# A change to a kernel

A Trainium2 kernel in Tile. Each change is traced through the code before it is run; then its result is given, and at the end why.

## The inputs

From the reference program:

~~~python
D_MODEL = 1024
BATCH = 1
SEQ = 2048
DEPTH = 1
CHUNK = 64
RET_HEADS = 4
RET_HEAD_DIM = D_MODEL // 8
RET_WIDTH = RET_HEADS * RET_HEAD_DIM
POOL_WINDOWS = (2, 4, 8, 16)
POOL_GROUPS = len(POOL_WINDOWS)
POOL_GROUP_DIM = D_MODEL // 8
POOL_WIDTH = POOL_GROUPS * POOL_GROUP_DIM
MIX_WIDTH = RET_WIDTH + POOL_WIDTH
IN_WIDTH = 4 * RET_WIDTH + POOL_WIDTH
D_FF = ((8 * D_MODEL // 3 + 127) // 128) * 128
CONV_WIDTH = 3
ROPE_BASE = 10000.0
LN_EPS = 1e-5
RMS_EPS = 1e-6
DEEPNORM_ALPHA = (2.0 * DEPTH) ** 0.25
DEEPNORM_BETA = (8.0 * DEPTH) ** -0.25
kernel_name = "hybrid_retention_pool_convffn_deepnorm"
_drawn_inputs = setup_inputs
def setup_inputs(seed: int = 0) -> dict:
    key = jax.random.key(seed)
    ks = jax.random.split(key, 20)
    f32 = jnp.float32
    L = DEPTH
    x = jax.random.normal(ks[0], (BATCH, SEQ, D_MODEL), f32)
    sd = D_MODEL ** -0.5
    w_qk = jax.random.normal(ks[1], (L, D_MODEL, 2 * RET_WIDTH), f32) * sd
    w_v = jax.random.normal(ks[2], (L, D_MODEL, RET_WIDTH), f32) * sd * DEEPNORM_BETA
    w_g = jax.random.normal(ks[3], (L, D_MODEL, RET_WIDTH), f32) * sd
    w_p = jax.random.normal(ks[4], (L, D_MODEL, POOL_WIDTH), f32) * sd * DEEPNORM_BETA
    w_in = jnp.concatenate([w_qk, w_v, w_g, w_p], axis=-1)
    w_pool = jax.random.normal(ks[5], (L, POOL_GROUPS, POOL_GROUP_DIM, POOL_GROUP_DIM), f32) * POOL_GROUP_DIM ** -0.5
    pool_scale = 1.0 + 0.1 * jax.random.normal(ks[6], (L, POOL_WIDTH), f32)
    w_out = jax.random.normal(ks[7], (L, MIX_WIDTH, D_MODEL), f32) * MIX_WIDTH ** -0.5 * DEEPNORM_BETA
    ln1_g = 1.0 + 0.05 * jax.random.normal(ks[8], (L, D_MODEL), f32)
    ln1_b = 0.02 * jax.random.normal(ks[9], (L, D_MODEL), f32)
    w_up = jax.random.normal(ks[10], (L, D_MODEL, 2 * D_FF), f32) * sd * DEEPNORM_BETA
    conv_w = jax.random.normal(ks[11], (L, CONV_WIDTH, D_FF), f32) * CONV_WIDTH ** -0.5
    conv_b = 0.02 * jax.random.normal(ks[12], (L, D_FF), f32)
    w_down = jax.random.normal(ks[13], (L, D_FF, D_MODEL), f32) * D_FF ** -0.5 * DEEPNORM_BETA
    ln2_g = 1.0 + 0.05 * jax.random.normal(ks[14], (L, D_MODEL), f32)
    ln2_b = 0.02 * jax.random.normal(ks[15], (L, D_MODEL), f32)
    return {"x": x, "w_in": w_in, "w_pool": w_pool, "pool_scale": pool_scale, "w_out": w_out,
            "ln1_g": ln1_g, "ln1_b": ln1_b, "w_up": w_up, "conv_w": conv_w, "conv_b": conv_b,
            "w_down": w_down, "ln2_g": ln2_g, "ln2_b": ln2_b}
def setup_inputs(seed=0):
    import zlib
    import numpy as np
    out = dict(_drawn_inputs(seed))
    spreads = {}
    factors = {'pool_scale': 3.073, 'ln1_b': 2.852, 'conv_b': 8.0, 'ln2_b': 2.869}
    for name, (base, spread) in spreads.items():
        noise = np.random.default_rng([zlib.crc32(name.encode()), seed]).standard_normal(out[name].shape)
        drawn = base * np.exp(spread * noise) if base else spread * noise
        out[name] = __import__('jax').numpy.asarray(drawn.astype(out[name].dtype))
    for name, factor in factors.items():
        out[name] = (out[name] * factor).astype(out[name].dtype)
    return out
~~~

## The kernel

This version passes the check below. Parts that the changes do not touch are left out, as marked.

~~~python
import math
from contextlib import ExitStack
import numpy as np
import concourse.bass as bass
import concourse.tile as tile
from concourse import mybir
from concourse._compat import with_exitstack
from concourse.masks import make_identity
F32 = mybir.dt.float32
F32R = mybir.dt.float32r
AF = mybir.ActivationFunctionType
ALU = mybir.AluOpType
AX = mybir.AxisListType
P = 128
S = 2048
DM = 1024
H = 4
DFF = 2816
NF = DFF // P
KD = DM // P
KH = KD // 2
TB = 512
NB = S // TB
SB = 2 * TB
NSB = S // SB
NS = TB // P
L = 128
WINDOWS = (2, 4, 8, 16)
HALO = 16
# ... lines 30 to 34 left out
OUT_ORDER = (4, 5, 0, 1, 6, 7, 2, 3)
POOL_TILES = (0, 2)
V, Q, K, PL, G = 0, 4, 8, 12, 16
IN_PAIRS = ((V, V + 1), (V + 2, V + 3)) + tuple(
    pair for h in range(H) for pair in ((Q + h, K + h), (PL + h, G + h)))
OPERANDS = ("a11", "s2", "s1", "a12", "s3", "a22", "s4")
PRODUCTS = {
    "p1": ("a11", "b11", "y", True), "p6": ("s2", "t2", "z", False), "p5": ("s1", "t1", "w", True),
    "p2": ("a12", "b21", "y", False), "p7": ("s3", "t3", "z", False),
    "p4": ("a22", "t4", "z", False), "p3": ("s4", "b22", "w", False),
# ... lines 45 to 50 stand in the diff
    dram = ctx.enter_context(tc.tile_pool(name="dram", bufs=1, space=bass.MemoryType.DRAM))
    proj = dram.tile([5 * H, P, S], F32, name="proj")
    mixT = dram.tile([2 * H, P, S], F32, name="mixT")
    y1 = dram.tile([S, DM], F32, name="y1")
    x1T = dram.tile([NSB, 2, 2, P, KH, TB], F32, name="x1T")
    sums_in = dram.tile([NSB, 4, P, KH, TB], F32, name="sums_in")
    sums_up = dram.tile([NSB, 4, P, KH, TB], F32, name="sums_up")
# ... lines 58 to 64 stand in the diff
    def psums(ph):
        return lambda name, bufs: ph.enter_context(
            tc.tile_pool(name=name, bufs=bufs, reuse_waits="tile", space=bass.MemoryType.PSUM))
    def split(hi, lo, src):
        nc.scalar.copy(hi, src)
        nc.vector.tensor_tensor(lo, src, hi.bitcast(F32), ALU.subtract)
    def mm3(ps, l_hi, l_lo, r_hi, r_lo, start, stop, **kw):
        nc.tensor.matmul(ps, l_hi, r_hi, start=start, stop=False, **kw)
        nc.tensor.matmul(ps, l_hi, r_lo, start=False, stop=False, **kw)
        nc.tensor.matmul(ps, l_lo, r_hi, start=False, stop=stop, **kw)
    const = ctx.enter_context(tc.tile_pool(name="const", bufs=1))
    ident = const.tile([P, P], F32, name="ident")
    make_identity(nc, ident)
    neg_half = const.tile([P, 4], F32, name="neg_half")
    nc.gpsimd.memset(neg_half, -0.5)
    warm = const.tile([P, 4], F32, name="warm")
    nc.scalar.activation(warm, neg_half, AF.Sigmoid)
# ... lines 82 to 100 stand in the diff
        def sums(self, x):
            add = nc.vector.tensor_tensor
            add(x["a22"], x["a21"], x["a22"], ALU.add)
            add(x["a21"], x["a11"], x["a21"], ALU.subtract)
            add(x["a11"], x["a22"], x["a11"], ALU.subtract)
            add(x["a12"], x["a12"], x["a11"], ALU.subtract)
            return {"s1": x["a22"], "s2": x["a11"], "s3": x["a21"], "s4": x["a12"]}
        def sums_to_dram(self, sb, j):
            x = {n: self.load_x(sb, n, j) for n in ("a21", "a22", "a11", "a12")}
            for name, a in self.sums(x).items():
# ... lines 111 to 117 stand in the diff
            for name in OPERANDS:
# ... lines 119 to 140 stand in the diff
                r["t3"] = r["b12"]
                sub(r["t3"], r["b22"], r["b12"])
            elif name == "t4":
# ... lines 144 to 150 stand in the diff
                return w
            if i not in self.raw:
                self.load_w(i)
            self.sum_of_w(self.raw[i], PRODUCTS[p][1])
            split(w[:, 0, :], w[:, 1, :], self.raw[i][PRODUCTS[p][1]])
            nc.gpsimd.dma_start(kept, w.bitcast(F32))
# ... lines 157 to 172 stand in the diff
                    made.append(self.prepare(*stream[len(made)]))
                op, _, c, opens = PRODUCTS[p]
                ps, w, x = self.bank(i, c), made[at], self.ops[i // self.n_pairs][op]
                for j in range(KH):
                    k = slice(j * P, (j + 1) * P)
                    mm3(ps, w[:, 0, k], w[:, 1, k], x[:, 0, j, :], x[:, 1, j, :],
# ... lines 179 to 185 stand in the diff
                self.finish(i, p, ps)
    def row_stat_rstd(dst, var, n):
        nc.gpsimd.tensor_tensor(dst, var, neg_half[:, :n], ALU.pow)
    def load_gb(pool, g, b):
        out = []
        for src in (g, b):
            r = pool.tile([P, DM], F32, name="gb", bufs=2)
# ... lines 193 to 195 left out
    def stats(st, y, n):
        nc.vector.bn_stats(st[:, n, :], y[:, n * 512:(n + 1) * 512])
    def layernorm(wk, st, y, gb, pieces=1):
        mv = wk.tile([P, 2], F32, name="mv", bufs=2)
        nc.vector.bn_aggr(mv, st.rearrange("p a b -> p (a b)"))
        nc.vector.tensor_scalar_add(mv[:, 1:2], mv[:, 1:2], LN_EPS)
        rs = wk.tile([P, 1], F32, name="rs", bufs=2)
        row_stat_rstd(rs, mv[:, 1:2], 1)
        nc.vector.scalar_tensor_tensor(y, y, mv[:, 0:1], gb[0], ALU.subtract, ALU.mult)
        for i in range(pieces):
            c = slice(i * DM // pieces, (i + 1) * DM // pieces)
            nc.vector.scalar_tensor_tensor(y[:, c], y[:, c], rs, gb[1][:, c], ALU.mult, ALU.add)
# ... lines 208 to 221 stand in the diff
            for n in range(len(units) + 2):
                if n < len(units):
                    self.steps += [(self.prep, units[n])]
                if n >= 2:
                    self.steps += [(self.gated, units[n - 2])]
# ... lines 227 to 233 stand in the diff
                nc.sync.dma_start(dst, t[src])
        def emit(self, count, ready):
            while count > 0 and self.steps and ready(*self.steps[0][1]):
                f, (b, h) = self.steps.pop(0)
# ... lines 238 to 244 stand in the diff
            return x.unsqueeze(1).broadcast_to([P, NS, P])
        def at(self, b):
            return slice(b * TB, (b + 1) * TB)
        def rope(self, b, i, name):
            x, z = self.tile(name), self.tile("z")
# ... lines 250 to 284 stand in the diff
                                    self.over_blocks(self.qdec[:, h, :]), ALU.mult)
        def states(self, b, h):
            r, n_kv = self.r[b, h], NS if b < NB - 1 else NS - 1
            ps = self.ps()
            for s in range(n_kv):
                nc.tensor.matmul(ps[:, cols(s)], r["kd"][:, cols(s)], r["v"][:, cols(s)],
                                 start=True, stop=True)
            old = self.tile("old")
# ... lines 293 to 300 left out
                    nc.vector.scalar_tensor_tensor(after[s], r["before"][s], GAMMA_L[h],
                                                   ps[:, cols(s)], ALU.mult, ALU.add)
        def outputs(self, b, h):
            r = self.r[b, h]
            ps_o = self.ps()
            for s in range(NS):
                first = b == 0 and s == 0
                nc.tensor.matmul(ps_o[:, cols(s)], r["sc"][:, cols(s)], r["v"][:, cols(s)],
                                 start=True, stop=first)
# ... lines 310 to 324 stand in the diff
            sg = self.tile("sg")
            nc.sync.dma_start(sg, proj[G + h, :, self.at(b)])
            ps = self.ps()
            for s in range(NS):
                nc.tensor.transpose(ps[:, cols(s)], r["rn"][:, cols(s)], ident)
            nc.vector.tensor_tensor(sg, ps, sg, ALU.mult)
            nc.gpsimd.dma_start(mixT[h, :, self.at(b)], sg)
        def pooled(self, b, g):
            w, n = WINDOWS[g], HALO + TB
            pt = self.lp.tile([P, n], F32, name="pt")
# ... lines 335 to 339 left out
            cur, half = pt, 1
            while half < w:
                nxt = self.lp.tile([P, n], F32, name="pw", bufs=2)
# ... lines 343 to 345 left out
                cur, half = nxt, 2 * half
            if b == 0:
                nc.vector.tensor_tensor(cur[:, HALO:2 * HALO], cur[:, HALO:2 * HALO],
                                        self.edge[:, g, :], ALU.mult)
            nc.vector.scalar_tensor_tensor(pt[:, HALO:], cur[:, HALO:], 1.0 / w, pt[:, HALO:],
                                           ALU.mult, ALU.subtract)
# ... lines 352 to 358 stand in the diff
                if plus is None:
                    nc.scalar.copy(o, ps)
                else:
                    nc.vector.tensor_tensor(o, plus, ps, ALU.add)
                sb, col = i // len(IN_PAIRS), IN_PAIRS[i % len(IN_PAIRS)][which]
                if col >= G:
                    sg = wk.tile([P, TB], F32, name="sgm")
                    nc.scalar.activation(sg, o, AF.Sigmoid)
                    nc.vector.tensor_tensor(o, o, sg, ALU.mult)
                c = sb * SB + half * TB
                nc.gpsimd.dma_start(proj[col, :, c:c + TB], o)
            def finish(i, p, ps):
                if p in ("p6", "p5"):
                    kept[p] = wk.tile([P, TB], F32, name="kept" + p)
                    nc.scalar.copy(kept[p], ps)
                elif p == "p2":
                    out(i, 0, 0, ps)
                elif p == "p7":
                    out(i, 1, 1, ps, kept["p5"])
                elif p == "p4":
# ... lines 379 to 393 stand in the diff
                    raw = lp.tile([P, HALO + TB], F32, name="pw", bufs=2)[:, :TB]
                    nc.sync.dma_start(raw, t["w_pool_t"])
                    scale = lp.tile([P, 4], F32, name="pscale")
# ... lines 397 to 412 stand in the diff
                nc.scalar.copy(o, ps)
                nc.gpsimd.dma_start(w_pool_out[m, i, :, j, :], o)
            def ready(b, h):
                return b < 2 or here[0] >= n + 5 + 2 * h
            here, due = [0], [0.0]
# ... lines 418 to 434 stand in the diff
            st.run(hook)
    def stage_mix(light):
# ... lines 437 to 459 stand in the diff
                for s in range(NS):
                    y = big.tile([P, DM], F32, name="y", bufs=5)
                    nc.sync.dma_start(y, t["x"][b * TB + s * P:b * TB + (s + 1) * P, :])
                    ys.append(y)
                    sts.append(wk.tile([P, 2, 6], F32, name="st", bufs=2 * NS))
# ... lines 465 to 471 stand in the diff
                        x1 = wk.tile([P, KH, P], F32, name="x1")
                        nc.scalar.copy(x1, pt.rearrange("p (k i) -> p k i", k=KH))
                        nc.gpsimd.dma_start(x1T[b // 2, b % 2, kh][:, :, tok], x1)
                    nc.scalar.mul(y, y, ALPHA)
# ... lines 476 to 482 stand in the diff
                    if j < KD - 1:
                        return
                    y, c = ys[s], slice(n * 512, (n + 1) * 512)
                    nc.vector.scalar_tensor_tensor(y[:, c], y[:, c], ALPHA, ps, ALU.mult, ALU.add)
                    stats(sts[s], y, n)
                    if n == 1:
                        layernorm(wk, sts[s], y, gb)
# ... lines 490 to 503 left out
            for b in range(NB):
                at = [0]
# ... lines 506 to 515 left out
                            load_mix(b + 1, k)
            while later:
                later.pop(0)()
    def stage_up():
# ... lines 520 to 526 stand in the diff
                    nc.scalar.copy(kept[p], ps)
                elif p == "p2":
                    kept[i, "v0"] = ps
                elif p == "p7":
                    g = kept[i, "g"] = wk.tile([P, 2 + SB], F32, name="g", bufs=2)
                    nc.gpsimd.tensor_copy(g[:, :2], g_halo[:, f, :])
                    nc.vector.tensor_tensor(g[:, 2 + TB:], kept["p5"], ps, ALU.add)
                elif p == "p4":
                    kept[i, "v1"] = ps
                elif p == "p3":
                    g = kept[i, "g"]
# ... lines 538 to 544 stand in the diff
                                                   ALU.add)
                    nc.vector.scalar_tensor_tensor(z, g[:, 0:SB], conv[:, f, 0:1], z, ALU.mult,
                                                   ALU.add)
                    sg = wk.tile([P, SB], F32, name="sg3")
                    nc.scalar.activation(sg, z, AF.Sigmoid)
# ... lines 550 to 559 stand in the diff
                    st.sums_to_dram(1, i - 4)
                if i == NF - 1 and p == "p1":
                    st.load_ops(1)
            for j in range(KH):
                st.sums_to_dram(0, j)
            st.load_ops(0)
            st.run(hook)
    def stage_down():
# ... lines 568 to 645 stand in the diff
    stage_down()
def _tables():
    f32 = np.float32
    inv = (f32(10000.0) ** (-np.arange(0, P, 2, dtype=f32) / f32(P))).astype(f32)
# ... lines 650 to 653 left out
    scale = P ** -0.5
# ... lines 655 to 658 left out
    kdec = np.stack([scale * np.exp(g * (L - 1.0 - i)) for g in lg], axis=1)
# ... lines 660 to 669 left out
def _layout(a):
    def quarters(left, right):
        both = np.stack([left, right]).reshape(2, 2, KH, P, P)
        return both.transpose(1, 0, 3, 2, 4).reshape(4, P, KH * P)
    def moving(w):
        return w.reshape(-1, 2, P, w.shape[1] // 512, 512).transpose(3, 0, 2, 1, 4)
# ... lines 676 to 678 left out
    up = a["w_up"][0].reshape(DM, 2 * NF, P)
    x = a["x"][0]
    conv = np.concatenate([a["conv_w"][0], a["conv_b"]], axis=0)
    return {
# ... lines 683 to 691 stand in the diff
        "ln1_g": a["ln1_g"][0], "ln1_b": a["ln1_b"][0],
        "ln2_g": a["ln2_g"][0], "ln2_b": a["ln2_b"][0],
    }
def kernel(**inputs):
# ... lines 696 to 711 left out
~~~

## The check

Each version is built for the chip and then run in the instruction-level simulator with its race detector on. The run must end, and the outputs must be finite and agree with the reference within bounds. A version can fail by a data race, a semaphore race, a deadlock, NaN or inf, wrong values, a read of memory that it has not written, or a refusal by the build. The simulator fills memory that was never written with NaN and refuses most reads of bytes that still belong to an earlier tile. Tile gives a tile its slot at its first write; tiles of one tag take their slots in the order in which the code first writes them, while other ready work may be reordered; a deadlock over slots is found when the kernel is built. The race detector takes semaphore waits and drains, with what follows from them, as order. Queue order serves between TensorE's matmuls and transposes, except in the row-tile case below; on another engine it does not order a compute instruction's write after an earlier compute instruction's read, whatever the distance. It also counts as data races, when nothing orders them, two engines on one PSUM bank and 32-partition quadrant, reads included; two matmuls from different row tiles of one tiling mode into one bank and quadrant; and two Pool instructions in which different Q7 cores both read or both write the same 16 partitions, the cores being counted from each operand's start partition. A wait on an engine's compute instruction covers its earlier compute instructions. Most reads of SBUF or PSUM bytes last written under another tensor's name are refused, padding included.

## Change 1, to the kernel above

~~~diff
--- before.py
+++ after.py
@@ -45,6 +45,8 @@
 }
 NAMES = tuple(PRODUCTS)
 LOOK = 4
+FH = NF // 2
+UP_ORDER = tuple(f for j in range(FH) for f in (j, j + FH))
 @with_exitstack
 def hybrid_block(ctx: ExitStack, tc: tile.TileContext, t: dict):
     nc = tc.nc
@@ -58,7 +60,8 @@
     cut_in = dram.tile([len(IN_PAIRS), 7, P, 2, KH * P], F32, name="cut_in")
     cut_up = dram.tile([NF, 7, P, 2, KH * P], F32, name="cut_up")
     w_pool_out = dram.tile([2, KD // 2, P, 2, 512], F32, name="w_pool_out")
-    uT = dram.tile([NF, P, S], F32, name="uT")
+    u_ops = dram.tile([7, NSB, FH, P, TB], F32, name="u_ops")
+    w_sums = dram.tile([2, FH, P, TB], F32, name="w_sums")
     def pools(ph):
         return lambda name, bufs=1, **kw: ph.enter_context(
             tc.tile_pool(name=name, bufs=bufs, reuse_waits="tile", **kw))
@@ -82,19 +85,41 @@
     g_halo = const.tile([P, NF, 2], F32, name="g_halo")
     nc.gpsimd.memset(g_halo, 0.0)
     conv = const.tile([P, NF, 4], F32, name="conv")
+    psy = ctx.enter_context(tc.tile_pool(name="psy", bufs=2, space=bass.MemoryType.PSUM))
+    psx = [ctx.enter_context(tc.tile_pool(name=n, bufs=1, space=bass.MemoryType.PSUM))
+           for n in ("psz0", "psz1", "psw")]
+    aux = ctx.enter_context(tc.tile_pool(name="aux", bufs=3, space=bass.MemoryType.PSUM))
+    ps_pools = {"y": (psy, psy), "z": psx[:2], "w": (psx[2], psx[2])}
+    def rotating(options):
+        at = [0]
+        def new():
+            at[0] += 1
+            return options[(at[0] - 1) % len(options)]()
+        return new
+    def bank_of(pool, name):
+        return lambda: pool.tile([P, TB], F32, name=name)
+    y_bank, aux_bank = bank_of(psy, "psy"), bank_of(aux, "pl")
+    main_bank = rotating([y_bank, bank_of(psx[0], "psz"), y_bank, bank_of(psx[1], "psz"),
+                          bank_of(psx[2], "psw")])
+    eight_banks = rotating([y_bank, bank_of(psx[0], "psz"), y_bank, bank_of(psx[1], "psz"),
+                            bank_of(psx[2], "psw"), aux_bank, aux_bank, aux_bank])
+    ring = ctx.enter_context(tc.tile_pool(name="ring", bufs=6))
+    tmp = ctx.enter_context(tc.tile_pool(name="tmp", bufs=1))
+    def new_w():
+        return ring.tile([P, 2, KH * P], F32R, name="w")
+    def temporary(name):
+        return lambda: tmp.tile([P, TB], F32, name=name)
+    new_x = rotating([temporary(n) for n in ("xq", "xk", "z", "qd", "vt")])
+    new_raw = rotating([temporary(n) for n in ("v", "kd", "sc", "sg", "old", "sq", "rn")])
     class Seven:
-        def __init__(self, ph, src, sum_of, n_pairs, w_src, cut, finish, new_x, new_w):
+        def __init__(self, ph, src, sum_of, n_pairs, w_src, cut, finish, plain=None):
             self.src, self.sum_of, self.n_pairs, self.w_src = src, sum_of, n_pairs, w_src
-            self.cut, self.finish, self.new_x, self.new_w = cut, finish, new_x, new_w
-            pool, psum = pools(ph), psums(ph)
-            self.op_pool = pool("op")
-            self.w_pool = pool("wp", 6)
-            y, w = psum("psy", 2), psum("psw", 1)
-            self.ps = {"y": (y, y), "w": (w, w), "z": (psum("psz0", 1), psum("psz1", 1))}
+            self.cut, self.finish, self.plain = cut, finish, plain
+            self.op_pool = pools(ph)("op")
             self.ops = [{} for _ in range(NSB)]
             self.raw, self.banks = {}, {}
         def load_x(self, sb, name, j):
-            x = self.new_x()
+            x = new_x()
             nc.sync.dma_start(x, self.src[sb, int(name[1]) - 1, int(name[2]) - 1, :, j, :]
                               if name[0] == "a" else self.sum_of[sb, int(name[1]) - 1, :, j, :])
             return x
@@ -111,7 +136,8 @@
                 nc.gpsimd.dma_start(self.sum_of[sb, int(name[1]) - 1, :, j, :], a)
         def split_op(self, sb, name, j, x):
             if name not in self.ops[sb]:
-                self.ops[sb][name] = self.op_pool.tile([P, 2, KH, TB], F32R, name="op", bufs=7)
+                slot = "s4" if name == "a21" else name
+                self.ops[sb][name] = self.op_pool.tile([P, 2, KH, TB], F32R, name="op" + slot)
             o = self.ops[sb][name]
             split(o[:, 0, j, :], o[:, 1, j, :], x)
         def load_ops(self, sb):
@@ -119,22 +145,23 @@
                 for j in range(KH):
                     self.split_op(sb, name, j, self.load_x(sb, name, j))
         def first_ops(self, sb):
+            for name in ("a11", "a12", "a21", "a22"):
+                for j in range(KH):
+                    self.split_op(sb, name, j, self.load_x(sb, name, j))
             for j in range(KH):
-                x = {n: self.load_x(sb, n, j) for n in ("a11", "a21", "a22", "a12")}
-                for name in ("a11", "a22", "a12"):
-                    self.split_op(sb, name, j, x[name])
+                x = {n: self.load_x(sb, n, j) for n in ("a21", "a22", "a11", "a12")}
                 for name, a in self.sums(x).items():
                     self.split_op(sb, name, j, a)
         def load_w(self, i):
             r = {}
             for n, name in enumerate(("b11", "b12", "b21", "b22")):
-                r[name] = self.new_w()
+                r[name] = new_raw()
                 nc.sync.dma_start(r[name], self.w_src[i, n])
             self.raw[i] = r
         def sum_of_w(self, r, name):
             sub = lambda out, a, b: nc.vector.tensor_tensor(out, a, b, ALU.subtract)
             if name == "t2":
-                r["t1"], r["t2"] = r["b11"], self.new_w()
+                r["t1"], r["t2"] = r["b11"], new_raw()
                 sub(r["t1"], r["b12"], r["b11"])
                 sub(r["t2"], r["b22"], r["t1"])
             elif name == "t3":
@@ -144,7 +171,10 @@
                 r["t4"] = r["t2"]
                 sub(r["t4"], r["b21"], r["t2"])
         def prepare(self, i, p):
-            w = self.w_pool.tile([P, 2, KH * P], F32R, name="w")
+            w = new_w()
+            if i < 0:
+                split(w[:, 0, :], w[:, 1, :], self.raw[0][p])
+                return w
             kept = self.cut[i % self.n_pairs, NAMES.index(p)]
             if i >= self.n_pairs:
                 nc.sync.dma_start(w.bitcast(F32), kept)
@@ -157,16 +187,36 @@
             return w
         def bank(self, i, c):
             if (i, c) not in self.banks:
-                self.banks[i, c] = self.ps[c][i % 2].tile([P, TB], F32, name="ps" + c)
+                self.banks[i, c] = ps_pools[c][i % 2].tile([P, TB], F32, name="ps" + c)
             return self.banks[i, c]
+        def first_pair(self):
+            self.load_w(0)
+            w, x = {}, self.ops[0]
+            for n, (c, half, parts) in enumerate((
+                    ("y", 0, ("a11", "b11", "a12", "b21")), ("w", 0, ("a11", "b12", "a12", "b22")),
+                    ("y", 1, ("a21", "b11", "a22", "b21")), ("z", 1, ("a21", "b12", "a22", "b22")))):
+                ps = ps_pools[c][0].tile([P, TB], F32, name="ps" + c)
+                for m in range(2):
+                    op, name = parts[2 * m:2 * m + 2]
+                    if name not in w:
+                        w[name] = self.prepare(-1, name)
+                    for j in range(KH):
+                        k = slice(j * P, (j + 1) * P)
+                        mm3(ps, w[name][:, 0, k], w[name][:, 1, k], x[op][:, 0, j, :],
+                            x[op][:, 1, j, :], m == 0 and j == 0, m == 1 and j == KH - 1,
+                            skip_group_check=True)
+                self.plain(n % 2, half, ps)
         def run(self, hook):
             n = self.n_pairs * NSB
             stream = []
-            for i in range(n + 1):
+            first = 0 if self.plain is None else 1
+            for i in range(first, n + 1):
                 stream += [(i, "p1")] * (i < n)
-                stream += [(i - 1, "p4"), (i - 1, "p3")] * (i > 0)
+                stream += [(i - 1, "p4"), (i - 1, "p3")] * (i > first)
                 stream += [(i, "p6"), (i, "p5"), (i, "p2"), (i, "p7")] * (i < n)
             made = []
+            if first:
+                self.first_pair()
             for at, (i, p) in enumerate(stream):
                 hook(i, p)
                 while len(made) < min(at + 1 + LOOK, len(stream)):
@@ -179,7 +229,7 @@
                         opens and j == 0, j == KH - 1, skip_group_check=True)
                 if p == "p1":
                     z = self.bank(i, "z")
-                    if i < 2:
+                    if i < 3:
                         nc.tensor.matmul(z, w[:, 0, 0:P], x[:, 0, 0, :], start=True, stop=True,
                                          skip_group_check=True)
                     nc.scalar.copy(z, ps)
@@ -208,14 +258,14 @@
     def cols(s):
         return slice(s * P, (s + 1) * P)
     class Light:
-        def __init__(self, lp, ps):
-            self.lp, self.ps = lp, ps
+        def __init__(self, lp):
+            self.lp, self.ps = lp, aux_bank
             self.state = lp.tile([P, H, P], F32, name="state")
             self.dmask = lp.tile([P, H, P], F32, name="dmask")
             self.qdec = lp.tile([P, H, P], F32, name="qdec")
             self.kdec = lp.tile([P, H], F32, name="kdec")
             self.edge = lp.tile([P, 4, HALO], F32, name="edge")
-            self.r, self.cs = {}, {}
+            self.r, self.cs = {}, (None, None)
             units = [(b, h) for b in range(2) for h in range(H)]
             units += [(b, h) for h in range(H) for b in range(2, NB)]
             self.steps = []
@@ -227,7 +277,8 @@
                 if 1 <= n <= len(units):
                     self.steps += [(self.outputs, units[n - 1])]
                 if n < len(units):
-                    self.steps += [(f, units[n]) for f in (self.scores, self.pooled, self.states)]
+                    self.steps += [(f, units[n]) for f in (self.turned_v, self.turned_k, self.scores,
+                                                           self.pooled, self.states)]
         def constants(self):
             for dst, src in ((self.dmask, "dmask"), (self.qdec, "qdec"), (self.kdec, "kdec"),
                              (self.edge, "edge"), (conv, "conv")):
@@ -238,7 +289,7 @@
                 f(b, h)
                 count -= 1
         def tile(self, name):
-            return self.lp.tile([P, TB], F32, name=name)
+            return tmp.tile([P, TB], F32, name=name)
         def blk(self, x):
             return x.rearrange("p (s i) -> p s i", s=NS)
         def over_blocks(self, x):
@@ -250,35 +301,38 @@
             nc.sync.dma_start(x, proj[i, :, self.at(b)])
             nc.sync.dma_start(z[0:64, :], proj[i, 64:128, self.at(b)])
             nc.sync.dma_start(z[64:128, :], proj[i, 0:64, self.at(b)])
-            nc.vector.tensor_tensor(x, x, self.cs[b][:, 0, :], ALU.mult)
-            nc.vector.tensor_tensor(z, z, self.cs[b][:, 1, :], ALU.mult)
+            nc.vector.tensor_tensor(x, x, self.cs[1][:, 0, :], ALU.mult)
+            nc.vector.tensor_tensor(z, z, self.cs[1][:, 1, :], ALU.mult)
             nc.vector.tensor_tensor(x, x, z, ALU.add)
             return x
         def prep(self, b, h):
-            if b not in self.cs:
-                cs = self.cs[b] = self.lp.tile([P, 2, TB], F32, name="cs", bufs=2)
-                nc.sync.dma_start(cs, t["cos_sin"][:, :, self.at(b)])
-                if b == NB - 1:
-                    self.cs.pop(b - 2, None)
+            if self.cs[0] != b:
+                self.cs = b, self.lp.tile([P, 2, TB], F32, name="cs")
+                nc.sync.dma_start(self.cs[1], t["cos_sin"][:, :, self.at(b)])
             r = self.r[b, h] = {}
             vt = r["vt"] = self.tile("vt")
             nc.sync.dma_start(vt, proj[V + h, :, self.at(b)])
             r["k"] = self.rope(b, K + h, "xk")
             r["q"] = self.rope(b, Q + h, "xq")
+        def turned_v(self, b, h):
+            r, ps = self.r[b, h], self.ps()
+            for s in range(NS):
+                nc.tensor.transpose(ps[:, cols(s)], r["vt"][:, cols(s)], ident)
+            r["v"] = self.tile("v")
+            nc.scalar.copy(r["v"], ps)
+        def turned_k(self, b, h):
+            r, ps = self.r[b, h], self.ps()
+            for s in range(NS):
+                nc.tensor.transpose(ps[:, cols(s)], r["k"][:, cols(s)], ident)
+            r["kd"] = self.tile("kd")
+            nc.scalar.activation(r["kd"], ps, AF.Copy, scale=self.kdec[:, h:h + 1])
         def scores(self, b, h):
-            r = self.r[b, h]
-            ps_v, ps_k, ps_s = self.ps(), self.ps(), self.ps()
+            r, ps = self.r[b, h], self.ps()
             for s in range(NS):
-                nc.tensor.transpose(ps_v[:, cols(s)], r["vt"][:, cols(s)], ident)
-            for s in range(NS):
-                nc.tensor.transpose(ps_k[:, cols(s)], r["k"][:, cols(s)], ident)
-            for s in range(NS):
-                nc.tensor.matmul(ps_s[:, cols(s)], r["k"][:, cols(s)], r["q"][:, cols(s)],
+                nc.tensor.matmul(ps[:, cols(s)], r["k"][:, cols(s)], r["q"][:, cols(s)],
                                  start=True, stop=True)
-            r["v"], r["kd"], r["sc"] = self.tile("v"), self.tile("kd"), self.tile("sc")
-            nc.scalar.copy(r["v"], ps_v)
-            nc.scalar.activation(r["kd"], ps_k, AF.Copy, scale=self.kdec[:, h:h + 1])
-            nc.vector.tensor_tensor(self.blk(r["sc"]), self.blk(ps_s),
+            r["sc"] = self.tile("sc")
+            nc.vector.tensor_tensor(self.blk(r["sc"]), self.blk(ps),
                                     self.over_blocks(self.dmask[:, h, :]), ALU.mult)
             q_d = r["qd"] = self.tile("qd")
             nc.vector.tensor_tensor(self.blk(q_d), self.blk(r["q"]),
@@ -310,15 +364,16 @@
                 if not first:
                     nc.tensor.matmul(ps_o[:, cols(s)], r["qd"][:, cols(s)], r["before"][s],
                                      start=False, stop=True)
+            rn = r["rn"] = self.tile("rn")
+            nc.scalar.copy(rn, ps_o)
             sq = self.tile("sq")
-            nc.scalar.activation(sq, ps_o, AF.Square)
+            nc.scalar.activation(sq, rn, AF.Square)
             ss = self.lp.tile([P, NS], F32, name="ss", bufs=2)
             nc.vector.tensor_reduce(ss, self.blk(sq), AX.X, ALU.add)
             nc.vector.tensor_scalar(ss, ss, 1.0 / P, RMS_EPS, ALU.mult, ALU.add)
             rstd = self.lp.tile([P, NS], F32, name="rstd", bufs=2)
             row_stat_rstd(rstd, ss, NS)
-            r["rn"] = self.tile("rn")
-            nc.vector.tensor_tensor(self.blk(r["rn"]), self.blk(ps_o),
+            nc.vector.tensor_tensor(self.blk(rn), self.blk(rn),
                                     rstd.unsqueeze(2).broadcast_to([P, NS, P]), ALU.mult)
         def gated(self, b, h):
             r = self.r.pop((b, h))
@@ -352,7 +407,6 @@
             nc.gpsimd.dma_start(mixT[H + g, :, self.at(b)], pt[:, HALO:])
     def stage_in(lp, light):
         with ExitStack() as ph:
-            wk = pools(ph)("wk1")
             kept = {}
             def out(i, which, half, ps, plus=None):
                 o = wk.tile([P, TB], F32, name="o", bufs=4)
@@ -379,15 +433,9 @@
                     out(i, 0, 1, ps)
                 elif p == "p3":
                     out(i, 1, 0, ps, kept["p6"])
-            def rotating(names):
-                at = [0]
-                def new():
-                    at[0] += 1
-                    return lp.tile([P, TB], F32, name=names[at[0] % len(names)])
-                return new
             st = Seven(ph, t["xT"], sums_in, len(IN_PAIRS), t["w_in"], cut_in, finish,
-                       rotating(("xq", "xk", "z", "qd", "vt")),
-                       rotating(("v", "kd", "sc", "sg", "old", "sq", "rn")))
+                       lambda which, half, ps: out(0, which, half, ps))
+            wk = pools(ph)("wk1")
             n = len(IN_PAIRS)
             def fold(k):
                 if k < 0:
@@ -397,16 +445,16 @@
                     nc.sync.dma_start(scale, t["pool_scale"])
                     for g in range(4):
                         nc.vector.tensor_scalar_mul(raw[:, cols(g)], raw[:, cols(g)], scale[:, g:g + 1])
-                    wpool = kept["wpool"] = lp.tile([P, 2, 4 * P], F32R, name="wpool")
+                    wpool = kept["wpool"] = wk.tile([P, 2, 4 * P], F32R, name="wpool")
                     split(wpool[:, 0, :], wpool[:, 1, :], raw)
                     return
                 (m, j), i = divmod(k // 2, 2), POOL_TILES[k % 2]
                 g, wpool = OUT_ORDER[2 * i + j] - H, kept["wpool"]
                 raw = lp.tile([P, HALO + TB], F32, name="pw", bufs=2)[:, :TB]
                 nc.sync.dma_start(raw, t["w_out"][m, i, :, j, :])
-                w = st.w_pool.tile([P, 2, KH * P], F32R, name="w")
+                w = new_w()
                 split(w[:, 0, :], w[:, 1, :], raw)
-                ps = light.ps()
+                ps = aux_bank()
                 mm3(ps, wpool[:, 0, cols(g)], wpool[:, 1, cols(g)], w[:, 0, :], w[:, 1, :],
                     True, True)
                 o = wk.tile([P, TB], F32, name="o", bufs=4)
@@ -418,17 +466,21 @@
             def hook(i, p):
                 if p != "p4" and p != "p3":
                     here[0] = i + (p != "p1")
-                if i == 1 and p == "p1":
+                if i == 2 and p == "p1":
                     light.constants()
                 if p == "p5" and 2 <= i < 6:
                     st.sums_to_dram(1, i - 2)
+                if i == 3 and p == "p1":
+                    st.load_w(0)
+                    for name in NAMES:
+                        st.prepare(0, name)
                 if p == "p2" and 4 <= i < 9:
                     for k in ((-1,), (0, 1), (2, 3), (4, 5), (6, 7))[i - 4]:
                         fold(k)
                 if i == n - 1 and p == "p1":
                     st.load_ops(1)
                 if i > n or i == n and p not in ("p1", "p6"):
-                    due[0] += 1.3
+                    due[0] += 1.45
                     light.emit(int(due[0]), ready)
                     due[0] -= int(due[0])
             st.first_ops(0)
@@ -437,23 +489,24 @@
         with ExitStack() as ph:
             pool = pools(ph)
             big, wk = pool("big2"), pool("wk2", 2)
-            mm = psums(ph)("mm2", 5)
-            def ps_mm():
-                return mm.tile([P, 512], F32, name="ps")
             wo = {}
             for n in range(2):
                 for i in range(KD // 2):
                     w = wo[n, i] = big.tile([P, 2, 1024], F32R, name="wo", bufs=8)
-                    raw = wk.tile([P, 1024], F32, name="raw2")
                     src = w_pool_out if i in POOL_TILES else t["w_out"]
-                    nc.sync.dma_start(raw, src[n, i].rearrange("p a b -> p (a b)"))
-                    split(w[:, 0, :], w[:, 1, :], raw)
+                    for j in range(2):
+                        raw = wk.tile([P, 512], F32, name="raw2")
+                        nc.sync.dma_start(raw, src[n, i, :, j, :])
+                        split(w[:, 0, j * 512:(j + 1) * 512], w[:, 1, j * 512:(j + 1) * 512], raw)
             gb = load_gb(big, "ln1_g", "ln1_b")
             later, mix = [], {}
             def load_mix(b, k):
-                raw = wk.tile([P, TB], F32, name="mr", bufs=3)
+                raw = wk.tile([P, TB], F32, name="mr")
                 nc.sync.dma_start(raw, mixT[k, :, b * TB:(b + 1) * TB])
-                m = mix[b, k] = big.tile([P, 2, TB], F32R, name="u", bufs=11)
+                if OUT_ORDER.index(k) < 3:
+                    m = mix[b, k] = new_w()
+                else:
+                    m = mix[b, k] = big.tile([P, 2, TB], F32R, name="u", bufs=7)
                 split(m[:, 0, :], m[:, 1, :], raw)
             def contract(b, between):
                 ys, sts, pss = [], [], {}
@@ -465,7 +518,7 @@
                 def turn(s):
                     y, tok = ys[s], cols(s)
                     for kh in range(2):
-                        pt = ps_mm()
+                        pt = aux_bank()
                         for j in range(KH):
                             k = kh * KH + j
                             nc.tensor.transpose(pt[:, cols(j)], y[:, cols(k)], ident)
@@ -476,7 +529,7 @@
                     nc.gpsimd.dma_start(y1[b * TB + s * P:b * TB + (s + 1) * P, :], y)
                 def step(n, j, s):
                     if j == 0:
-                        pss[n, s] = ps_mm()
+                        pss[n, s] = main_bank()
                     c, tok = slice((j % 2) * 512, (j % 2 + 1) * 512), cols(s)
                     a, w, ps = mix[b, OUT_ORDER[j]], wo[n, j // 2], pss[n, s]
                     mm3(ps, a[:, 0, tok], a[:, 1, tok], w[:, 0, c], w[:, 1, c], j == 0, j == KD - 1)
@@ -520,7 +573,7 @@
         with ExitStack() as ph:
             kept = {}
             def finish(i, p, ps):
-                sb, f = divmod(i, NF)
+                sb, f = i // NF, UP_ORDER[i % NF]
                 h0, h1 = slice(0, TB), slice(TB, SB)
                 if p in ("p6", "p5"):
                     kept[p] = wk.tile([P, TB], F32, name="kept" + p)
@@ -538,7 +591,7 @@
                     nc.vector.tensor_tensor(g[:, 2:2 + TB], kept["p6"], ps, ALU.add)
                     if sb < NSB - 1:
                         nc.gpsimd.tensor_copy(g_halo[:, f, :], g[:, SB:])
-                    z = wk.tile([P, SB], F32, name="zz", bufs=2)
+                    z = wk.tile([P, SB], F32, name="zz", bufs=4)
                     nc.scalar.activation(z, g[:, 2:], AF.Identity, bias=conv[:, f, 3:4],
                                          scale=conv[:, f, 2:3])
                     nc.vector.scalar_tensor_tensor(z, g[:, 1:1 + SB], conv[:, f, 1:2], z, ALU.mult,
@@ -550,10 +603,28 @@
                     nc.vector.tensor_tensor(z[:, h0], z[:, h0], kept[i, "v0"], ALU.mult)
                     nc.vector.tensor_tensor(z[:, h1], z[:, h1], kept[i, "v1"], ALU.mult)
                     nc.vector.tensor_tensor(z, z, sg, ALU.mult)
-                    nc.gpsimd.dma_start(uT[f, :, sb * SB:(sb + 1) * SB], z)
-            st = Seven(ph, x1T, sums_up, NF, t["w_up"], cut_up, finish,
-                       lambda: wk.tile([P, TB], F32, name="xr", bufs=5),
-                       lambda: wk.tile([P, TB], F32, name="raw", bufs=7))
+                    to_down(sb, f, z)
+            def to_down(sb, f, z):
+                h0, h1, j = slice(0, TB), slice(TB, SB), f % FH
+                def keep(name, a):
+                    nc.gpsimd.dma_start(u_ops[OPERANDS.index(name), sb, j], a)
+                def add(name, a, b, op):
+                    r = wk.tile([P, TB], F32, name="us", bufs=4)
+                    nc.vector.tensor_tensor(r, a, b, op)
+                    keep(name, r)
+                    return r
+                if f < FH:
+                    kept["left"] = z
+                    keep("a11", z[:, h0])
+                    return
+                left = kept["left"]
+                keep("a12", z[:, h0])
+                keep("a22", z[:, h1])
+                add("s3", left[:, h0], left[:, h1], ALU.subtract)
+                s1 = add("s1", left[:, h1], z[:, h1], ALU.add)
+                s2 = add("s2", s1, left[:, h0], ALU.subtract)
+                add("s4", z[:, h0], s2, ALU.subtract)
+            st = Seven(ph, x1T, sums_up, NF, t["w_up"], cut_up, finish)
             wk = pools(ph)("wk3")
             def hook(i, p):
                 if p == "p5" and 4 <= i < 8:
@@ -568,78 +639,120 @@
         with ExitStack() as ph:
             pool = pools(ph)
             big, wk = pool("big4"), pool("wk4", 2)
-            dn = psums(ph)("dn4", 8)
-            order, made, at = [], [], [0]
-            for b in range(NB):
-                order += [(n, i) for n in range(2) for i in range(NF // 2)]
-            def weight():
-                i = at[0]
-                at[0] += 1
-                while len(made) < min(i + 3, len(order)):
-                    raw = big.tile([P, 1024], F32, name="raw4", bufs=3)
-                    w = big.tile([P, 2, 1024], F32R, name="wd", bufs=6)
-                    n, k = order[len(made)]
-                    nc.sync.dma_start(raw, t["w_down"][n, k].rearrange("p a b -> p (a b)"))
-                    split(w[:, 0, :], w[:, 1, :], raw)
-                    made.append(w)
-                return made[i]
-            us = {}
-            def load_u(b, f):
-                if (b, f) in us or b == NB:
-                    return
-                raw = wk.tile([P, TB], F32, name="ur", bufs=4)
-                nc.sync.dma_start(raw, uT[f, :, b * TB:(b + 1) * TB])
-                u = us[b, f] = big.tile([P, 2, TB], F32R, name="u4", bufs=25)
+            order = ("p1", "p6", "p5", "p2", "p7", "p4", "p3")
+            ws, us, ys, sts, part = {}, {}, {}, {}, {}
+            def load_w(name, f):
+                raw = new_raw()
+                if name in ("t1", "t2"):
+                    nc.sync.dma_start(raw, w_sums[int(name[1]) - 1, f])
+                else:
+                    nc.sync.dma_start(raw, t["w_down"]["b11 b12 b21 b22".split().index(name), f])
+                return raw
+            def make_w(p, f):
+                name = PRODUCTS[p][1]
+                sub = lambda out, a, b: nc.vector.tensor_tensor(out, a, b, ALU.subtract)
+                if name[0] == "b" or name == "t1":
+                    raw = load_w(name, f)
+                elif name == "t2":
+                    raw, b12, t1 = (load_w(n, f) for n in ("b22", "b12", "b11"))
+                    sub(t1, b12, t1)
+                    sub(raw, raw, t1)
+                    nc.gpsimd.dma_start(w_sums[0, f], t1)
+                    nc.gpsimd.dma_start(w_sums[1, f], raw)
+                else:
+                    raw, less = (load_w(n, f) for n in
+                                 (("b22", "b12") if name == "t3" else ("b21", "t2")))
+                    sub(raw, raw, less)
+                w = ws[p, f] = big.tile([P, 2, 512], F32R, name="wd", bufs=16)
+                split(w[:, 0, :], w[:, 1, :], raw)
+            def make_u(p, sb, f):
+                raw = new_x()
+                nc.sync.dma_start(raw, u_ops[OPERANDS.index(PRODUCTS[p][0]), sb, f])
+                u = us[p, sb, f] = new_w()
                 split(u[:, 0, :], u[:, 1, :], raw)
+            def add(out, a, b):
+                nc.vector.tensor_tensor(out, a, b, ALU.add)
+            def tokens(sb, half, s):
+                return sb * SB + half * TB + s * P
+            def rows(sb, s):
+                for half in range(2):
+                    y = ys[sb, s, half] = big.tile([P, DM], F32, name="y4", bufs=4 * NS)
+                    r0 = tokens(sb, half, s)
+                    nc.sync.dma_start(y, y1[r0:r0 + P, :])
+                    sts[sb, s, half] = wk.tile([P, 2, 6], F32, name="st4", bufs=4 * NS)
+                part[sb, s] = big.tile([P, TB], F32, name="part", bufs=2 * NS)
+            def normed(sb, s, half, last):
+                y, st, r0 = ys[sb, s, half], sts[sb, s, half], tokens(sb, half, s)
+                out = t["out"][r0:r0 + P, :]
+                layernorm(wk, st, y, gb, 2 if last else 1)
+                if last:
+                    for q, h in ((nc.sync, slice(0, 512)), (nc.scalar, slice(512, DM))):
+                        q.dma_start(out[:, h], y[:, h])
+                else:
+                    nc.gpsimd.dma_start(out, y)
+            def done(p, sb, s, ps):
+                c1, c2 = slice(0, 512), slice(512, DM)
+                if p == "p1":
+                    rows(sb, s)
+                y, z, u = ys[sb, s, 0], ys[sb, s, 1], part[sb, s]
+                if p == "p1":
+                    nc.scalar.copy(u, ps)
+                    add(y[:, c1], y[:, c1], ps)
+                elif p == "p6":
+                    add(u, u, ps)
+                elif p == "p5":
+                    add(y[:, c2], y[:, c2], ps)
+                    add(z[:, c2], z[:, c2], ps)
+                    add(y[:, c2], y[:, c2], u)
+                elif p == "p2":
+                    add(y[:, c1], y[:, c1], ps)
+                    stats(sts[sb, s, 0], y, 0)
+                elif p == "p7":
+                    add(u, u, ps)
+                    add(z[:, c2], z[:, c2], u)
+                    add(z[:, c1], z[:, c1], u)
+                    stats(sts[sb, s, 1], z, 1)
+                elif p == "p4":
+                    add(z[:, c1], z[:, c1], ps)
+                    stats(sts[sb, s, 1], z, 0)
+                    normed(sb, s, 1, False)
+                elif p == "p3":
+                    add(y[:, c2], y[:, c2], ps)
+                    stats(sts[sb, s, 0], y, 1)
+                    normed(sb, s, 0, sb == NSB - 1)
+            stream = [(p, sb, f) for p in order for sb in range(NSB) for f in range(FH)]
+            u_made, w_made, pss = [0], [0], {}
+            def ahead(at):
+                while u_made[0] < min(at + 4, len(stream)):
+                    make_u(*stream[u_made[0]])
+                    u_made[0] += 1
+                p, sb, f = stream[at]
+                need = order.index(p) * FH + (f + 4 if sb == 0 else FH + f + 4)
+                while w_made[0] < min(need, order.index(p) * FH + FH + f + 4 if sb else
+                                      order.index(p) * FH + FH, 7 * FH):
+                    make_w(order[w_made[0] // FH], w_made[0] % FH)
+                    w_made[0] += 1
+            def step(p, sb, f, s):
+                if f == 0:
+                    pss[s] = eight_banks()
+                w, u = ws[p, f], us[p, sb, f]
+                mm3(pss[s], u[:, 0, cols(s)], u[:, 1, cols(s)], w[:, 0, :], w[:, 1, :],
+                    f == 0, f == FH - 1)
+                if f == FH - 1:
+                    done(p, sb, s, pss[s])
             gb = load_gb(big, "ln2_g", "ln2_b")
-            for b in range(NB):
-                last = b == NB - 1
-                ys, sts, pss, ws = [], [], {}, {}
+            tail = 5
+            for at, (p, sb, f) in enumerate(stream[:-tail]):
+                ahead(at)
                 for s in range(NS):
-                    ys.append(big.tile([P, DM], F32, name="y4", bufs=5))
-                    sts.append(wk.tile([P, 2, 6], F32, name="st4", bufs=2 * NS))
-                def step(n, j, s):
-                    if j == 0:
-                        pss[n, s] = dn.tile([P, 512], F32, name="pd")
-                    if (n, j // 2) not in ws:
-                        ws[n, j // 2] = weight()
-                    c, tok = slice((j % 2) * 512, (j % 2 + 1) * 512), cols(s)
-                    a, w, ps = us[b, j], ws[n, j // 2], pss[n, s]
-                    mm3(ps, a[:, 0, tok], a[:, 1, tok], w[:, 0, c], w[:, 1, c], j == 0, j == NF - 1)
-                    if j < NF - 1:
-                        return
-                    y, c, r0 = ys[s], slice(n * 512, (n + 1) * 512), b * TB + s * P
-                    if n == 0:
-                        nc.sync.dma_start(y, y1[r0:r0 + P, :])
-                    nc.vector.tensor_tensor(y[:, c], y[:, c], ps, ALU.add)
-                    stats(sts[s], y, n)
-                    if n == 1:
-                        out = t["out"][r0:r0 + P, :]
-                        if not last:
-                            layernorm(wk, sts[s], y, gb)
-                            nc.gpsimd.dma_start(out, y)
-                        else:
-                            layernorm(wk, sts[s], y, gb, 2)
-                            for q, h in ((nc.sync, slice(0, 512)), (nc.scalar, slice(512, DM))):
-                                q.dma_start(out[:, h], y[:, h])
-                cut = NF if not last else 12
-                for j in range(NF):
-                    load_u(b, j)
-                    load_u(b, min(j + 1, NF - 1))
-                    for s in range(NS):
-                        step(0, j, s)
-                for j in range(cut):
-                    for s in range(NS):
-                        step(1, j, s)
-                    if not last and j >= NF - 3:
-                        load_u(b + 1, j - NF + 3)
-                for s in range(NS):
-                    for j in range(cut, NF):
-                        step(1, j, s)
+                    step(p, sb, f, s)
+            ahead(len(stream) - 1)
+            for s in range(NS):
+                for p, sb, f in stream[-tail:]:
+                    step(p, sb, f, s)
     with ExitStack() as ph:
         lp = pools(ph)("light")
-        lps = psums(ph)("lps", 3)
-        light = Light(lp, lambda: lps.tile([P, 512], F32, name="pl"))
+        light = Light(lp)
         stage_in(lp, light)
         stage_mix(light)
     stage_up()
@@ -683,9 +796,10 @@
         "xT": x.reshape(NSB, 2, TB, 2, KH, P).transpose(0, 1, 3, 5, 4, 2),
         "x": x,
         "w_in": np.stack([quarters(tiles[:, i], tiles[:, j]) for i, j in IN_PAIRS]),
-        "w_up": np.stack([quarters(up[:, f], up[:, NF + f]) for f in range(NF)]),
+        "w_up": np.stack([quarters(up[:, f], up[:, NF + f]) for f in UP_ORDER]),
         "w_out": moving(a["w_out"][0].reshape(KD, P, DM)[list(OUT_ORDER)].reshape(DM, DM)),
-        "w_down": moving(a["w_down"][0]),
+        "w_down": a["w_down"][0].reshape(2, FH, P, 2, 512).transpose(0, 3, 1, 2, 4).reshape(
+            4, FH, P, 512),
         "w_pool_t": a["w_pool"][0].transpose(2, 0, 1),
         "pool_scale": a["pool_scale"][0].reshape(4, P).T,
         "conv": conv.reshape(4, NF, P).transpose(2, 1, 0),
~~~

### Trace

1. Hunks, in the diff's order.
   - `FH = 11` and `UP_ORDER` are added.
   - `uT` is replaced by `u_ops` and `w_sums` in DRAM.
   - PSUM becomes global: `psy` 2, `psz0`, `psz1`, `psw` 1 each, `aux` 3. `ring` has 6 slots of tag `w`. `tmp` has one slot per tag. `new_x` rotates over 5 tags, `new_raw` over 7.
   - `Seven`: operand tags become `"op" + slot`, and `first_ops` loads a11, a12, a21, a22, then the sums.
   - `load_w` and `sum_of_w` take `new_raw`. `prepare` takes `new_w` and gains a branch for `i < 0`.
   - `first_pair` is new, and `run` starts the stream at pair 1 when `plain` is given. The z-priming test becomes `i < 3`.
   - `Light`: `tmp` tiles, one `cs`, separate `turned_v` and `turned_k`, `rn` copied out of PSUM.
   - `stage_in`: at `i == 3 and p == "p1"` the hook calls `st.load_w(0)` and prepares all seven names.
   - `stage_mix`: half-size raw tiles, part of `mix` in the ring, `main_bank` and `aux_bank`.
   - `stage_up`: `to_down` writes `u_ops`; `UP_ORDER` is applied.
   - `stage_down`: rewritten as seven products.
   - The layouts of `w_up` and `w_down` change.

2. PSUM count: 2+1+1+1+3 = 8 banks of 2 KiB, exactly the 16 KiB per partition. `bank` uses the names `psy`, `psz`, `psw`, the same as `bank_of` gives, so no second tag is made in a pool. The count fits.

3. `start` is true at m=0, j=0 only and `stop` at m=1, j=3. Four ring tiles are held out of 6. The products are right.

4. Does a21 clash with s4 in tag `ops4`? `first_ops` makes a21 first. The s4 tile, in the same slot, is first written in the loop of sums, and its write waits for the last reader of a21, in `first_pair`. Nothing in `first_pair` needs s4, since it reads only a11, a12, a21, a22. The sums loop does hold `new_x` tiles until s4 is split, but `first_pair` takes none. The wait resolves.

5. The `run` stream with `first = 1`, by index: 0 (1,p1), 1 (1,p6), 2 (1,p5), 3 (1,p2), 4 (1,p7), 5 (2,p1), 6 (1,p4), 7 (1,p3), 8 (2,p6), 9 (2,p5), 10 (2,p2), 11 (2,p7), 12 (3,p1), 13 (2,p4), 14 (2,p3), 15 (3,p6), 16 (3,p5), 17 (3,p2), 18 (3,p7). `hook(i, p)` stands before `while len(made) < min(at + 1 + LOOK, len(stream))`. At `at = 11` the list grows to 16 entries, so when the hook for index 12 runs, (3,p1) and (3,p6) are already prepared. (3,p5) is not.

6. `new_raw` calls. `first_pair` takes 4 (positions 0-3 of v, kd, sc, sg, old, sq, rn). Each pair takes 4 in `load_w` and one in `sum_of_w` for t2. Pair 1 takes calls 5-9, pair 2 takes 10-14, pair 3 takes 15-19. Pair 3 thus sits at positions 0 (b11), 1 (b12), 2 (b21), 3 (b22), 4 (t2). After (3,p6), b11 holds t1.

7. Does ordinary lookahead already overrun the seven tags? `load_w(3)` reuses positions 0-3. Pair 2 sat at 2 (b11), 3 (b12), 4 (b21), 5 (b22), 6 (t2). Its t1 and t3 (positions 2 and 3) were last read in preparing (2,p5) and (2,p7), indices 9 and 11, earlier in the code than index 12. Position 4 is taken at index 15, after (2,p4) at 13 read b21. Consecutive pairs fit.

8. Now the hook at index 12. `st.load_w(0)` takes calls 20-23: positions 5, 6, 0, 1. Positions 5 and 6 are free once (2,p4) and (2,p3) have been split. Position 0, tag `v`, holds pair 3's t1, and position 1, tag `kd`, holds pair 3's b12. Are they dead? `PRODUCTS["p5"]` reads t1, and t3 is made by `sub(r["t3"], r["b22"], r["b12"])` in place for p7. Both reads are at indices 16 and 18, issued after this hook. `self.raw[3]` remains in the dict, so `if i not in self.raw` does not reload. All five pair-3 tiles are in fact live, leaving 2 of 7 tags free for 4 loads.

9. Can the scheduler simply run the later reads first? The DMA that first writes pair 0's new b21 needs the only `v` slot, which is released after the split of (3,p5). That for b22 needs the `kd` slot, released after the split of (3,p7). Those splits write ring tiles, tag `w`, through `w = new_w()`. Tiles of tag `w` are first written in code order, and the hook's seven `st.prepare(0, name)` calls write theirs before (3,p5) writes its own.

10. What do the hook's ring tiles need? `prepare(0, "p1")` splits b11 at position 5 and can proceed. `prepare(0, "p6")` computes `sub(r["t2"], r["b22"], r["t1"])`, so it needs pair 0's b22, at tag `kd`. It also takes call 24, position 2, where pair 3's b21 waits for (3,p2) at index 17. Its ring tile cannot be written before these.

11. The cycle: ring tile of (0,p6) waits for pair 0's b22 load; that load waits for the release of pair 3's b12/t3 tile; the release waits for the split of (3,p7); that split writes a ring tile that must come after the ring tile of (0,p6). The tags have `bufs=1`, so no spare slot breaks it. Six ring slots do not help, since the order rather than the number blocks.

12. Does anything cut it? `tmp` is built with `bufs=1`, and `prepare` is printed in full, with no copy of pair 3's tiles elsewhere. The condition `i == 3 and p == "p1"` holds exactly once with `first = 1`. Nothing cuts it.

13. Remaining places, briefly.
    - The z-priming at `i < 3`: pairs 1 and 2 touch `psz1` and `psz0` first, so both get their written bits.
    - Tail of `stage_down`: `tail = 5` holds five ring tiles of 6 and five `wd` of 16, which fits.
    - The p3/p4 formulas in `done` add u = p1+p6+p7 to z, and p1+p6+p5 to y, consistent with the seven-product scheme.
    - `t2` is written to `w_sums` in p6 and read back later under the same name.
    - In `stage_mix`, when `load_mix(b + 1, k)` runs is partly left out; no verdict rests on it.

14. Weighing: the slot cycle in the pair-0 preparation depends on no timing, only on code order and single-slot tags. It is met when the kernel is built, before any value exists. No other fault found comes earlier. The forecast is a deadlock over slots, closed between the `new_raw` tags and the ring.

Verdict before the run: it deadlocks (chance of passing: 4 in 100).

### Result

The version deadlocked.

~~~text
DeadlockException: Deadlock detected!
Tile pt_2365 (needed by I-2366, InstMemset from kernel.py::391) is waiting for a slot of tag 'pt' (without tag= or offset=, a tile's tag is its name) of pool 'light' (bufs=1); all of that tag's slots are held by pt_2204.
Tile cs_2770 (needed by I-2771, InstDMACopy from kernel.py::311) is waiting for a slot of tag 'cs' (without tag= or offset=, a tile's tag is its name) of pool 'light' (bufs=1); all of that tag's slots are held by cs_2110.
Tile pw_1379 (needed by I-1380, InstDMACopy from kernel.py::454) is waiting for a slot of tag 'pw' (without tag= or offset=, a tile's tag is its name) of pool 'light' (bufs=2); all of that tag's slots are held by pw_1204, pw_1216.
Tile kd_710 (needed by I-711, InstDMACopy from kernel.py::159) is waiting for a slot of tag 'kd' (without tag= or offset=, a tile's tag is its name) of pool 'tmp' (bufs=1); all of that tag's slots are held by kd_604.
Tile v_708 (needed by I-709, InstDMACopy from kernel.py::159) is waiting for a slot of tag 'v' (without tag= or offset=, a tile's tag is its name) of pool 'tmp' (bufs=1); all of that tag's slots are held by v_602.
Tile sg_804 (needed by I-805, InstDMACopy from kernel.py::159) is waiting for a slot of tag 'sg' (without tag= or offset=, a tile's tag is its name) of pool 'tmp' (bufs=1); all of that tag's slots are held by sg_608.
Tile old_806 (needed by I-807, InstDMACopy from kernel.py::159) is waiting for a slot of tag 'old' (without tag= or offset=, a tile's tag is its name) of pool 'tmp' (bufs=1); all of that tag's slots are held by old_683.
Tile rn_810 (needed by I-811, InstDMACopy from kernel.py::159) is waiting for a slot of tag 'rn' (without tag= or offset=, a tile's tag is its name) of pool 'tmp' (bufs=1); all of that tag's slots are held by rn_706.
[cut]
~~~

## Trying a fix

Step 11 found it: `kd_710` is pair 0's b22 and waits for `kd_604`, pair 3's b12; `v_708`, its b21, waits for `v_602`. `sg_804` to `rn_810` are pair 4's loads. The message is cut. Pair 0 needs five temporaries outside the seven `new_raw` tags.

~~~diff
--- before.py
+++ after.py
@@ -153,8 +153,8 @@
                 for name, a in self.sums(x).items():
                     self.split_op(sb, name, j, a)
-        def load_w(self, i):
-            r = {}
+        def load_w(self, i, new=new_raw):
+            r = {"new": new}
             for n, name in enumerate(("b11", "b12", "b21", "b22")):
-                r[name] = new_raw()
+                r[name] = new()
                 nc.sync.dma_start(r[name], self.w_src[i, n])
             self.raw[i] = r
@@ -162,5 +162,5 @@
             sub = lambda out, a, b: nc.vector.tensor_tensor(out, a, b, ALU.subtract)
             if name == "t2":
-                r["t1"], r["t2"] = r["b11"], new_raw()
+                r["t1"], r["t2"] = r["b11"], r["new"]()
                 sub(r["t1"], r["b12"], r["b11"])
                 sub(r["t2"], r["b22"], r["t1"])
@@ -472,5 +472,5 @@
                     st.sums_to_dram(1, i - 2)
                 if i == 3 and p == "p1":
-                    st.load_w(0)
+                    st.load_w(0, new_x)
                     for name in NAMES:
                         st.prepare(0, name)
~~~

Pair 0 takes four loads and one t2, exactly the five `new_x` tags, whose earlier uses all stand before the hook. Pair 3 keeps its `new_raw` tiles, and pair 4 returns to the five-call cadence. Four lookahead tiles leave two ring slots, enough for seven short-lived splits. No space is added. The remaining risk is a later fault in the mix prefetch or the rewritten down stage, neither of which this run reached. Chance of passing: 77 in 100.

The patched version passed the check.

The pass confirms that the temporaries at this hook were the fault; nothing was run on a chip. The patch cures it and keeps the change. The x loads of the following `sums_to_dram` now wait for pair 0's tiles. "Pair 0 needs five temporaries outside" is too strong: by step 8 two of the seven tags are free even at this hook, and by the code, preparing pair 0 right after `self.first_pair()`, from the tiles already loaded, would also fit the seven tags, untested.

## Why change 1 failed

The rule that decides is the printed one: tiles of one tag are first written in code order, and each `tmp` tag has one slot. Before the change pair 0 stood first in the stream, and no hook loaded and prepared a whole pair in the middle of it. Consecutive pairs took five of the seven tags each, and a reused tile's last read was already issued.

On a chip. The build stops while the instructions are being ordered, so no program exists and nothing reaches a chip.

The trace in hindsight. The forecast was right. Steps 8, 9 and 11 decided it, with the need of (0,p6) for pair 0's b22 from step 10.

Step 10 is false in "pair 3's b21 waits for (3,p2) at index 17": `sub(r["t4"], r["b21"], r["t2"])` reads it again for (3,p4), index 20, so the `sc` slot is held longer.

Step 13 is false in "pairs 1 and 2 touch `psz1` and `psz0` first": `first_pair` writes `ps_pools["z"][0]`, which is `psz0`, at n=3. Pair 1 is the first to touch `psz1`, but pair 2 is not the first to touch `psz0`.

Step 13 is loose on `done`: the branches of p3 and p4 add `ps`, while `u` is added in those of p5 and p7; the sums it gives are right. The `mix` timing there rested partly on left-out lines; the patched version leaves those lines unchanged and passed, so the check found no fault there.

To carry over. When a hook adds tiles to single-slot rotating tags in the middle of a lookahead stream, list which of those tags hold tiles with reads still to be issued. Then check whether those reads write a tile of another tag that must come after the hook's own tiles.
